# A change to a kernel

A Trainium2 kernel in raw Bass. Each change is traced through the code before it is run; then its result is given, and at the end why.

## The inputs

From the reference program:

~~~python
D_MODEL = 1024
BATCH = 1
SEQ = 256
DEPTH = 1
DEC_BATCH = 1
DEC_SEQ = 2048
PAST_LEN = 256
GRID_W = 64
GLA_HEADS = 4
GLA_DK = 64
GLA_DV = 128
GLA_LOWRANK = 16
GLA_GATE_NORM = 16.0
GLA_CHUNK = 64
ATT_HEADS = 8
ATT_KV_HEADS = 2
HEAD_DIM = 64
ROPE_AXIS_DIM = HEAD_DIM // 2
ROPE_THETA = 10000.0
Q_BLOCK = 128
D_FF = -(-8 * D_MODEL // (3 * 256)) * 256
N_MOD = 6
EPS = 1e-6
SPLIT_SIZES = (GLA_HEADS * GLA_DK, GLA_HEADS * GLA_DK, GLA_HEADS * GLA_DV, GLA_HEADS * GLA_DV,
               2 * GLA_LOWRANK, ATT_HEADS * HEAD_DIM, ATT_KV_HEADS * HEAD_DIM, ATT_KV_HEADS * HEAD_DIM)
D_IN_PROJ = sum(SPLIT_SIZES)
D_MIX = GLA_HEADS * GLA_DV + ATT_HEADS * HEAD_DIM
kernel_name = 'hybrid_gla_gqa_prefix_dit_step'
F32 = jnp.float32
_drawn_inputs = setup_inputs
def setup_inputs(seed: int = 0) -> dict:
    key = jax.random.key(seed)
    ks = jax.random.split(key, 24)
    nrm = jax.random.normal
    D = D_MODEL
    return {
        'x_prompt': nrm(ks[0], (BATCH, SEQ, D), F32),
        'x_sample': nrm(ks[1], (DEC_BATCH, DEC_SEQ, D), F32),
        'cache_k': nrm(ks[2], (DEC_BATCH, DEPTH, PAST_LEN, ATT_KV_HEADS, HEAD_DIM), F32),
        'cache_v': nrm(ks[3], (DEC_BATCH, DEPTH, PAST_LEN, ATT_KV_HEADS, HEAD_DIM), F32),
        'state_gla_fwd': nrm(ks[4], (DEC_BATCH, DEPTH, GLA_HEADS, GLA_DK, GLA_DV), F32),
        'state_gla_bwd': nrm(ks[5], (DEC_BATCH, DEPTH, GLA_HEADS, GLA_DK, GLA_DV), F32),
        'c': nrm(ks[6], (DEC_BATCH, D), F32),
        'c_ctx': nrm(ks[7], (D,), F32),
        'ada_w': nrm(ks[8], (DEPTH, D, N_MOD * D), F32) * D ** -0.5,
        'ada_b': nrm(ks[9], (DEPTH, N_MOD * D), F32) * 0.02,
        'norm1_g': 1.0 + 0.02 * nrm(ks[10], (DEPTH, D), F32),
        'norm2_g': 1.0 + 0.02 * nrm(ks[11], (DEPTH, D), F32),
        'w_in': nrm(ks[12], (DEPTH, D, D_IN_PROJ), F32) * D ** -0.5,
        'w_gk2': nrm(ks[13], (DEPTH, 2, GLA_LOWRANK, GLA_HEADS * GLA_DK), F32) * GLA_LOWRANK ** -0.5,
        'b_gk2': nrm(ks[14], (DEPTH, 2, GLA_HEADS * GLA_DK), F32) * 0.1,
        'gla_norm_g': 1.0 + 0.02 * nrm(ks[15], (DEPTH, GLA_DV), F32),
        'q_norm_g': 1.0 + 0.02 * nrm(ks[16], (DEPTH, HEAD_DIM), F32),
        'k_norm_g': 1.0 + 0.02 * nrm(ks[17], (DEPTH, HEAD_DIM), F32),
        'w_out': nrm(ks[18], (DEPTH, D_MIX, D), F32) * D_MIX ** -0.5,
        'w_ffn1': nrm(ks[19], (DEPTH, D, D_FF), F32) * D ** -0.5,
        'w_ffn3': nrm(ks[20], (DEPTH, D, D_FF), F32) * D ** -0.5,
        'w_ffn2': nrm(ks[21], (DEPTH, D_FF, D), F32) * D_FF ** -0.5,
        'final_g': 1.0 + 0.02 * nrm(ks[22], (D,), F32),
    }
def setup_inputs(seed=0):
    import zlib
    import numpy as np
    out = dict(_drawn_inputs(seed))
    spreads = {}
    factors = {'cache_k': 8.0,
     'cache_v': 8.0,
     'state_gla_fwd': 42.384,
     'state_gla_bwd': 41.289,
     'norm1_g': 3.301,
     'norm2_g': 12.319,
     'gla_norm_g': 7.974,
     'q_norm_g': 8.0,
     'k_norm_g': 8.142,
     'final_g': 7.956}
    for name, (base, spread) in spreads.items():
        noise = np.random.default_rng([zlib.crc32(name.encode()), seed]).standard_normal(out[name].shape)
        drawn = base * np.exp(spread * noise) if base else spread * noise
        out[name] = __import__('jax').numpy.asarray(drawn.astype(out[name].dtype))
    for name, factor in factors.items():
        out[name] = (out[name] * factor).astype(out[name].dtype)
    return out
~~~

## The kernel

This version passes the check below. Parts that the changes do not touch are left out, as marked.

~~~python
from contextlib import ExitStack
import numpy as np
import concourse.bass as bass
from concourse import mybir
F32 = mybir.dt.float32
F32R = mybir.dt.float32r
U32 = mybir.dt.uint32
ALU = mybir.AluOpType
ACT = mybir.ActivationFunctionType
AX = mybir.AxisListType
P = 128
D_MODEL = 1024
KC = D_MODEL // P
# ... lines 14 to 16 left out
N_LAT = T_LAT // P
N_CTX = T_CTX // P
NT = N_LAT + N_CTX
GH = 4
DK = 64
DV = 128
# ... lines 23 to 25 left out
HD = 64
D_GLA = 2 * GH * DK + 2 * GH * DV + 2 * LR
# ... lines 28 to 38 left out
def wait(eng, sem, value):
    if not (isinstance(value, int) and value <= 0):
        eng.wait_ge(sem, value)
class Step:
    def __init__(self, half, par, static):
        self.half, self.par, self.static = half, par, static
    def first(self, u):
        return self.static and 2 * self.half + self.par == u
    def at(self, off):
        t = 2 * self.half + self.par - off if self.static else self.half * 2 + (self.par - off)
        if self.static:
            return (t, t // 2, t % 2) if 0 <= t < NT else None
        return t, self.half + (self.par - off) // 2, (self.par - off) % 2
def steps(eng, depth, body):
    first = (depth + 2) // 2
    for u in range(2 * first):
        body(Step(u // 2, u % 2, True))
    with eng.Fori(first, N_LAT // 2) as i:
        for par in range(2):
            body(Step(i, par, False))
    for u in range(N_LAT, NT + depth):
        body(Step(u // 2, u % 2, True))
# ... lines 61 to 69 left out
class Phase:
# ... lines 71 to 75 left out
    def semaphores(self, names):
        new = [self.nc.alloc_semaphore(name=f"{self.name}_{n}") for n in names.split()]
        self.handles += new
        return new
# ... lines 80 to 82 left out
    def sb(self, name, shape, dt=F32):
        return self.stack.enter_context(self.nc.sbuf_tensor(f"{self.name}_{name}", shape, dt))
    def ps(self, name, cols=512):
        return self.stack.enter_context(self.nc.psum_tensor(f"{self.name}_{name}", [P, cols], F32))
def modulation(nc, g):
    NCH = N_MOD * D_MODEL // 512
    with ExitStack() as stack:
        ph = Phase(nc, stack, "mod")
        s = ph.s
        (s.rows, s.w0, s.w1, s.silu, s.tr, s.cT, s.acc, s.bias, s.out, s.back, s.mtr, s.mT, s.done) = ph.semaphores(
# ... lines 93 to 104 left out
        p_tr = ph.ps("p_tr")
        p_acc = [ph.ps("p_acc0"), ph.ps("p_acc1")]
        ada_w = g.ada_w.rearrange("l (k p) n -> p (l k) n", p=P)
        with nc.Block() as block:
# ... lines 109 to 128 left out
            def _(act):
                act.wait_ge(s.rows, 16 * 7)
                act.activation(srow[:, :], crow[:, :], ACT.Silu).then_inc(s.silu, 1)
            @block.tensor
            def _(pe):
                pe.wait_ge(s.silu, 1)
                pe.transpose(p_tr[:, 0:2 * KC], srow[:, :], g.ident[0:2 * KC, 0:2 * KC])
                pe.transpose(p_tr[:, 2 * KC:4 * KC], nrow[:, :], g.ident[0:2 * KC, 0:2 * KC]).then_inc(s.tr, 1)
                pe.wait_ge(s.cT, 1)
                def chunk(n, half, par):
                    pe.wait_ge(s.w[par], (half + 1) * 16)
# ... lines 140 to 149 left out
                pe.transpose(p_tr[:, 64:64 + 2 * N_MOD * KC], modr[:, :], g.ident[0:96, 0:96]).then_inc(s.mtr, 1)
            @block.vector
            def _(dve):
                dve.memset(g.neg_half[:, :], -0.5)
                dve.wait_ge(s.tr, 1)
                dve.tensor_copy(nT[:, :], p_tr[:, 2 * KC:4 * KC])
                dve.tensor_copy(cT[:, :], p_tr[:, 0:2 * KC]).then_inc(s.cT, 1)
# ... lines 157 to 162 left out
                dve.tensor_copy(modT[:, :, :, :], p_tr[:, 64:64 + 2 * N_MOD * KC].rearrange("p (c m k) -> p c m k", c=2, m=N_MOD)).then_inc(s.mT, 1)
# ... lines 164 to 166 left out
                        dve.scalar_tensor_tensor(g.lnp[:, n, c, 0, :], modT[:, c, 3 * n + 1, :], 1.0,
                                                 nT[:, n * KC:(n + 1) * KC], ALU.add, ALU.mult)
                        last = dve.tensor_copy(g.lnp[:, n, c, 1, :], modT[:, c, 3 * n, :])
                last.then_inc(s.done, 1)
                dve.wait_ge(s.done, 1)
# ... lines 172 to 184 stand in the diff
    def load(self, sp, T):
        t, half, par = T
        wait(sp, self.s.tr, t - 1)
        src = self.g.x_tile(t)
        sp.dma_start(self.x[:, par, :], src).then_inc([self.s.x0, self.s.x1][par], 16)
    def squares(self, act, T):
        t, half, par = T
        act.wait_ge([self.s.x0, self.s.x1][par], (half + 1) * 16)
        wait(act, self.s.sq, t)
        act.activation(self.junk[:, :], self.x[:, par, :], ACT.Square, accum_out=self.ss[:, par, :]).then_inc(self.s.sq, 1)
    def normalise(self, dve, T):
        t, half, par = T
        dve.wait_ge(self.s.sq, t + 1)
        dve.tensor_scalar(self.ms[:, par, :], self.ss[:, par, :], 1.0 / D_MODEL, EPS, ALU.mult, ALU.add).then_inc(self.s.ms, 1)
        dve.wait_ge(self.s.rstd, t + 1)
        dve.tensor_scalar(self.x[:, par, :], self.x[:, par, :], self.rstd[:, par, :], None, ALU.mult).then_inc(self.s.xn, 1)
    def root(self, pool, T):
        t, half, par = T
        pool.wait_ge(self.s.ms, t + 1)
        pool.tensor_tensor(self.rstd[:, par, :], self.ms[:, par, :], self.g.neg_half[:, 0:1], ALU.pow).then_inc(self.s.rstd, 1)
    def transpose(self, pe, T):
        t, half, par = T
        pe.wait_ge(self.s.xn, t + 1)
        wait(pe, self.s.hT, t)
        for k in range(KC):
            last = pe.transpose(self.p_tr[:, k * P:(k + 1) * P], self.x[:, par, k * P:(k + 1) * P], self.g.ident[:, :])
        last.then_inc(self.s.tr, 1)
# ... lines 212 to 230 stand in the diff
    def sp_part(sp):
        for k in range(n_k):
            wait(sp, s.w_lo, k - W_STAGES + 1)
            sp.dma_start(stage[:, k % W_STAGES, 0:cols], w_dram[k * P:(k + 1) * P, :]).then_inc(arrived[k % W_STAGES], 16)
    def act_part(act):
        for k in range(n_k):
            act.wait_ge(arrived[k % W_STAGES], 16 * (k // W_STAGES + 1))
            act.activation(w_hi[:, k, :], stage[:, k % W_STAGES, 0:cols], ACT.Copy).then_inc(s.w_hi, 1)
    def dve_part(dve):
        for k in range(n_k):
            dve.wait_ge(s.w_hi, k + 1)
            dve.tensor_tensor(w_lo[:, k, :], stage[:, k % W_STAGES, 0:cols], w_hi[:, k, :].bitcast(F32), ALU.subtract).then_inc(s.w_lo, 1)
    return sp_part, act_part, dve_part
def split_product(pe, out, parts, first, last):
    (ah, al), (bh, bl) = parts
    pe.matmul(out, ah, bh, start=first, stop=False)
    pe.matmul(out, ah, bl, start=False, stop=False)
    return pe.matmul(out, al, bh, start=False, stop=last)
# ... lines 249 to 251 left out
def attention_projection(nc, g):
    NH = AH + KVH
    with ExitStack() as stack:
        ph = Phase(nc, stack, "qkv")
        s = ph.s
        (s.gain, s.gmul, s.rope0, s.rope1, s.mq, s.mkv, s.eq, s.ekv, s.psq, s.ssh, s.msh, s.rsh, s.cs, s.qn, s.m1, s.m2,
         s.rot, s.hq, s.lo_q, s.hk, s.lo_k, s.vhi, s.vlo, s.ptr, s.eptr, s.eptk, s.qout0, s.qout1, s.cache) = ph.semaphores(
            "gain gmul rope0 rope1 mq mkv eq ekv psq ssh msh rsh cs qn m1 m2 rot hq lo_q hk lo_k vhi vlo ptr eptr eptk qout0 qout1 cache")
        fr = Front(ph, s, g, 0, s.mkv)
# ... lines 261 to 286 left out
        with nc.Block() as block:
            @block.sync
            def _(sp):
                q_g, k_g = g.q_norm_g, g.k_norm_g
                half = HD // 4
                with nc.allow_non_contiguous_dma(reason="gains"):
                    for n, gg in enumerate((q_g, k_g)):
                        sp.dma_start(gsrc[:, 2 * n, :], gg.to_broadcast([P, HD])).then_inc(s.gain, 16)
                        for a in range(2):
                            for h in range(2):
                                src = gg[:, (2 * a + 1 - h) * half:(2 * a + 2 - h) * half].to_broadcast([P, half])
                                sp.dma_start(gsrc[:, 2 * n + 1, (2 * a + h) * half:(2 * a + h + 1) * half], src).then_inc(s.gain, 16)
                def step(U):
                    if T := U.at(5):
                        t, hf, par = T
                        sp.wait_ge(s.eptr, t + 1)
                        sp.dma_start(g.qT_tile(t), qT[:, par].rearrange("p h q -> p (h q)").bitcast(F32)).then_inc([s.qout0, s.qout1][par], 16)
                        if cond_of(t):
                            r = (t - N_LAT) * P
                            sp.dma_start(g.new_k[r:r + P, :], rot[:, par, AH:NH, :].rearrange("p h d -> p (h d)")).then_inc(s.cache, 16)
                            sp.dma_start(g.new_v[r:r + P, :], qkv[:, par, NH * HD:D_ATT]).then_inc(s.cache, 16)
# ... lines 308 to 313 stand in the diff
                    if U.first(1):
                        w_sp(sp)
# ... lines 316 to 321 stand in the diff
                def step(U):
                    if T := U.at(3):
                        t, hf, par = T
                        act.wait_ge(s.mq, t + 1)
                        wait(act, s.vlo, t - 1)
                        act.activation(qkv[:, par, 0:NQ], p_q[par][:, :], ACT.Copy).then_inc(s.eq, 1)
                        act.wait_ge(s.mkv, t + 1)
                        act.activation(qkv[:, par, NQ:D_ATT], p_kv[:, 0:D_ATT - NQ], ACT.Copy).then_inc(s.ekv, 1)
# ... lines 330 to 333 left out
                    if T := U.at(4):
                        t, hf, par = T
                        act.wait_ge(s.ptr, t + 1)
                        if isinstance(t, int) and t < 2:
# ... lines 338 to 340 left out
                        act.activation(qT[:, par], p_t[:, 0:AH * P].rearrange("p (h q) -> p h q", h=AH), ACT.Copy).then_inc(s.eptr, 1)
                        kt = key_tile(t)
                        col = kt * P
                        act.activation(g.keysT[:, :, :, bass.ds(col, P)],
                                       p_t[:, AH * P:(AH + 4) * P].rearrange("p (g a q) -> p g a q", g=KVH, a=2), ACT.Copy).then_inc(s.eptk, 1)
                    if T := U.at(0):
                        fr.squares(act, T)
                    if T := U.at(1):
                        fr.modulate(act, T)
                    if U.first(1):
                        w_act(act)
                steps(act, 4, step)
                act.wait_ge(s.eptk, NT)
            @block.vector
            def _(dve):
# ... lines 356 to 361 left out
                def step(U):
                    if T := U.at(3):
# ... lines 364 to 377 left out
                        dve.tensor_tensor(v_here[:, :, HD:2 * HD], src, v_here[:, :, 0:HD].bitcast(F32), ALU.subtract).then_inc(s.vlo, 1)
# ... lines 379 to 389 left out
                        dve.tensor_tensor(qhl[:, :, 1, :], rot[:, par, 0:AH, :], qhl[:, :, 0, :].bitcast(F32), ALU.subtract).then_inc(s.lo_q, 1)
                        dve.wait_ge(s.hk, t + 1)
                        dve.tensor_tensor(khl[:, :, 2, :], rot[:, par, AH:NH, :], khl[:, :, 0, :].bitcast(F32), ALU.subtract).then_inc(s.lo_k, 1)
# ... lines 393 to 423 left out
            def _(pe):
                def step(U):
# ... lines 426 to 440 left out
                    if T := U.at(2):
                        t, hf, par = T
                        pe.wait_ge(s.split, t + 1)
# ... lines 444 to 456 left out
def attention(nc, g):
# ... lines 458 to 464 left out
    FULL = T_LAT // ROW
# ... lines 466 to 469 left out
    with ExitStack() as stack:
        ph = Phase(nc, stack, "att")
# ... lines 472 to 527 left out
            def step(self, e, j, v, i0, n, turn, load=None):
                S = Names()
                S.now = (e, j) if e is not None else None
                S.load = load
                S.low, S.val, S.fin = self.done[1], self.done[0], None
                S.early = self.pieces(v, i0, n) if n and (e is None or e.nds == 1) else []
                S.turn = (v, self.item(s.aux, v.n + 1)) if turn else None
                S.turn_sums = (self.out, self.item(s.oo, self.out.n + 1)) if self.out is not None else None
                if self.fin is not None:
                    S.fin = (self.fin, self.item(s.rec, self.fin.n + 1))
                S.max = self.pieces(v, i0, n) if n and not S.early else []
                S.store = self.store
                self.store, self.out = self.out, self.fin
                self.fin = S.val[0] if S.val is not None and S.val[1] == S.val[0].nds - 1 else None
                self.done = [self.done[1], self.done[2], S.now]
                return S
# ... lines 544 to 569 left out
        with nc.Block() as block:
            @block.sync
            def _(sp):
                for t in range(2):
                    sp.dma_start(ckr[:, t].rearrange("p g d -> p (g d)"), g.cache_k[t * P:(t + 1) * P, :]).then_inc(s.ck, 16)
                    sp.dma_start(cvr[:, t].rearrange("p g d -> p (g d)"), g.cache_v[t * P:(t + 1) * P, :]).then_inc(s.cv, 16)
                def load(v):
                    src = g.qT_tile(v.qt)[:, v.kv * ROW:(v.kv + 1) * ROW]
                    sp.dma_start(qa[:, v.q, :].bitcast(F32), src).then_inc(s.q[v.q], 16)
                    sp.dma_start(qb[0:HD, v.q, :].bitcast(F32), src[0:HD, :]).then_inc(s.q[v.q], 16)
                def step(S):
                    if S.load is not None:
                        n = S.load.n
                        wait(sp, s.st, of(n - Q_SLOTS + 1).g0 if isinstance(n, int) and n >= Q_SLOTS else (n - Q_SLOTS + 1) * NS)
                        load(S.load)
                schedule(sp, step)
# ... lines 586 to 616 left out
            def _(pe):
# ... lines 618 to 625 left out
                def piece(v, i, item):
# ... lines 627 to 635 left out
                    else:
                        h0 = 2 * (i - G4 * FULL if v.nds > 1 else i)
# ... lines 638 to 642 left out
                def step(S):
# ... lines 644 to 679 left out
                    if S.val:
                        b, j = S.val
                        pe.wait_ge(s.lo, b.g0 + (j + 1))
# ... lines 683 to 698 left out
            def _(act):
                act.wait_ge(s.ctr, 1)
                for t in range(2):
                    act.activation(g.keysT[:, :, :, (N_LAT + t) * P:(N_LAT + t + 1) * P],
                                   p_s[0][:, t * 512:(t + 1) * 512].rearrange("p (g a q) -> p g a q", g=KVH, a=2), ACT.Copy).then_inc(s.cte, 1)
                def step(S):
                    if S.turn:
# ... lines 706 to 708 left out
                        act.activation(qb[HD:P, v.q, :], bank[HD:P, :], ACT.Copy).then_inc(s.aux, 1)
                    if S.fin:
# ... lines 711 to 713 left out
                        act.activation(osb[:, :], p_o[b.kv][HD:P, :], ACT.Copy).then_inc(s.osb, 1)
                    if S.now:
# ... lines 716 to 718 left out
                        wait(act, s.lo, e.g0 + (j - SLOTS_P + 1))
# ... lines 720 to 728 left out
                        act.activation(thi[:, sl, :], prob[:, sl, :], ACT.Copy).then_inc(s.hi, 1)
                schedule(act, step)
            @block.vector
            def _(dve):
# ... lines 733 to 744 left out
                for t in range(2):
                    v_here = g.vals[:, (N_LAT + t) * KVH:(N_LAT + t + 1) * KVH, :]
                    dve.tensor_tensor(v_here[:, :, HD:2 * HD], cvr[:, t], v_here[:, :, 0:HD].bitcast(F32), ALU.subtract)
                    last = dve.tensor_tensor(ckp[:, t, :, 2, :], ckr[:, t], ckp[:, t, :, 0, :].bitcast(F32), ALU.subtract)
                last.then_inc(s.ckl, 1)
                dve.wait_ge(s.zero, 1)
                def piece(v, i, item):
# ... lines 752 to 758 left out
                    else:
                        h0 = 2 * (i - G4 * FULL if v.nds > 1 else i)
                        dve.tensor_reduce(mx[:, v.kv, h0:h0 + 2, FULL], bank[:, :].rearrange("p (h k) -> p h k", h=2), AX.X, ALU.max).then_inc(s.mx, 1)
# ... lines 762 to 766 left out
                def step(S):
                    for p in S.early:
                        piece(*p)
                    if S.low:
                        b, j = S.low
                        sl = b.step_no[j] % SLOTS_P
                        dve.wait_ge(s.hi, b.g0 + (j + 1))
                        dve.tensor_tensor(tlo[:, sl, :], prob[:, sl, :], thi[:, sl, :].bitcast(F32), ALU.subtract).then_inc(s.lo, 1)
                    if S.turn_sums:
# ... lines 776 to 778 left out
                        if not (isinstance(b.qt, int) and b.qt == 0):
# ... lines 780 to 794 left out
                        piece(*p)
                schedule(dve, step)
def gla_projection(nc, g):
    NB = 4
    BW = D_GLA // NB
# ... lines 800 to 809 stand in the diff
        out = ph.sb("out", [P, 2, D_GLA])
        p_b = [ph.ps(f"p_b{j}") for j in range(NB)]
        w_sp, w_act, w_dve = load_split_weights(ph, s, g.w_in[0, :, 0:D_GLA], KC, D_GLA, w_hi, w_lo, stage)
        def evacuate(eng, copy, T, banks):
            t, hf, par = T
            for j in banks:
                eng.wait_ge(b[j], t + 1)
                if not (isinstance(t, int) and t < 2):
                    eng.wait_ge(o[par], hf * 16)
                copy(out[:, par, j * BW:(j + 1) * BW], p_b[j][:, 0:BW]).then_inc(e[j], 1)
        with nc.Block() as block:
# ... lines 821 to 874 stand in the diff
                            wait(pe, e[j], t)
# ... lines 876 to 886 stand in the diff
    NG = 2 * GH * DK
    with ExitStack() as stack:
        ph = Phase(nc, stack, "gs")
        s = ph.s
        (s.const, s.wgz, s.lr0, s.lr1, s.in0, s.in1, s.v0, s.v1, s.lrp, s.lrT, s.gk, s.ab, s.ex1, s.ln, s.mn, s.gate, s.cum, s.dec,
         s.e1, s.e2, s.e3, s.edec, s.qs, s.qt, s.kt, s.ke, s.tq, s.tk, s.u, s.etq, s.etk, s.scan, s.ub, s.out0, s.out1,
         s.init, s.z, s.fin) = ph.semaphores(
            "const wgz lr0 lr1 in0 in1 v0 v1 lrp lrT gk ab ex1 ln mn gate cum dec e1 e2 e3 edec qs qt kt ke tq tk u etq etk scan ub out0 out1 init z fin")
# ... lines 895 to 905 left out
        e1 = ph.sb("e1", [P, GH, 2, DK])
        e2 = ph.sb("e2", [P, GH, 2, DK])
        e3 = ph.sb("e3", [P, GH, 2, DK])
# ... lines 909 to 922 left out
        with nc.Block() as block:
            @block.sync
            def _(sp):
# ... lines 926 to 934 left out
                def step(U):
                    if T := U.at(4):
                        t, hf, par = T
                        sp.wait_ge(s.etq, t + 1)
                        sp.wait_ge(s.etk, t + 1)
                        sp.dma_start(g.qkT_tile(t), qkT[:, par].rearrange("p h a q -> p (h a q)")).then_inc(s.out[par], 16)
                    if T := U.at(0):
                        t, hf, par = T
                        wait(sp, s.lrp, t - 1)
                        sp.dma_start(lr[:, par, :], g.proj_tile(t)[:, LR0:D_GLA]).then_inc(s.low[par], 16)
                    if T := U.at(2):
                        t, hf, par = T
                        wait(sp, s.u, t - 1)
                        sp.dma_start(vin[:, par, :], g.proj_tile(t)[:, V0:V0 + GH * DV]).then_inc(s.vin[par], 16)
                steps(sp, 4, step)
                sp.wait_ge(s.out0, 16 * (NT // 2))
                sp.wait_ge(s.out1, 16 * (NT // 2))
                sp.wait_ge(s.scan, 2 * GH * NT)
# ... lines 953 to 955 left out
            def _(pool):
                pool.memset(wg[:, :, :, :], 0.0).then_inc(s.wgz, 1)
                def step(U):
                    if T := U.at(2):
                        t, hf, par = T
                        pool.wait_ge(s.inp[par], (hf + 1) * 16)
                        pool.wait_ge(s.e3, t + 1)
                        wait(pool, s.u, t)
                        pool.tensor_tensor(ke[:, :, :, :], bc(qk[:, par, GH * DK:V0].rearrange("p (h d) -> p h d", h=GH), 2, 2),
                                           e3[:, :, :, :], ALU.mult).then_inc(s.ke, 1)
                steps(pool, 4, step)
            @block.tensor
            def _(pe):
                pe.wait_ge(s.const, 16 * 6)
                def step(U):
# ... lines 971 to 976 left out
                    if T := U.at(2):
                        t, hf, par = T
                        pe.wait_ge(s.gate, t + 1)
                        wait(pe, s.e3, t)
# ... lines 981 to 1022 left out
            def _(act):
                def step(U):
# ... lines 1025 to 1029 left out
                    if T := U.at(2):
# ... lines 1031 to 1035 left out
                        act.activation(e1[:, :, :, :], r3(p_inc), ACT.Exp, scale=1.0 / 16).then_inc(s.e1, 1)
                        act.activation(e2[:, :, :, :], r3(p_inc), ACT.Exp, scale=-1.0 / 16).then_inc(s.e2, 1)
                        act.activation(e3[:, :, :, :], r3(p_exc), ACT.Exp, scale=1.0 / 16).then_inc(s.e3, 1)
# ... lines 1039 to 1121 left out
def gla_outputs(nc, g):
    with ExitStack() as stack:
        ph = Phase(nc, stack, "go")
# ... lines 1125 to 1136 left out
        sq = ph.sb("sq", [P, GH, DV])
        ss = ph.sb("ss", [P, GH])
        ms = ph.sb("ms", [P, GH])
# ... lines 1140 to 1146 left out
        p_b = ph.ps("p_b")
# ... lines 1148 to 1162 left out
                def step(U):
                    if T := U.at(4):
                        t, hf, par = T
                        sp.wait_ge(s.et, t + 1)
                        sp.dma_start(g.mix_tile(tile_at(t))[:, 0:GH * P], mT[:, par, :]).then_inc(s.st[par], 16)
                    if T := U.at(0):
                        t, hf, par = T
                        wait(sp, s.o, t - 1)
                        src = g.qkT_tile(tile_at(t)).rearrange("p (h a c q) -> p h a c q", h=GH, a=2, c=2)
                        for c in range(2):
                            sp.dma_start(qp[:, par, :, 3 * c, :], src[:, :, 0, c, :]).then_inc(s.qk[par], 16)
                        sp.dma_start(kT[:, par], g.qkT_tile(tile_at(t)).rearrange("p (h a q) -> p h a q", h=GH, a=2)[:, :, 1, :]).then_inc(s.qk[par], 16)
                        wait(sp, s.sg, t - 1)
                        sp.dma_start(vo[:, par, :], g.proj_tile(tile_at(t))[:, V0:V0 + 2 * GH * DV]).then_inc(s.vo[par], 16)
# ... lines 1177 to 1183 left out
            def _(pool):
                pool.wait_ge(s.const, 32)
                def step(U):
                    if T := U.at(2):
                        t, hf, par = T
                        pool.wait_ge(s.ms, t + 1)
                        pool.tensor_tensor(rs[:, :], ms[:, :], g.neg_half[:, 0:GH], ALU.pow).then_inc(s.rs, 1)
                    if T := U.at(1):
                        t, hf, par = T
                        pool.wait_ge(s.sg, t + 1)
                        wait(pool, s.mix, t)
                        pool.tensor_tensor(gg[:, :, :], sg[:, :, :], bc(gg_[:, :], 1, GH), ALU.mult).then_inc(s.gg, 1)
                steps(pool, 4, step)
# ... lines 1197 to 1300 left out
def output_projection(nc, g):
    with ExitStack() as stack:
        ph = Phase(nc, stack, "op")
# ... lines 1304 to 1317 left out
        x1 = ph.sb("x1", [P, 2, D_MODEL])
        xn = ph.sb("xn", [P, D_MODEL])
        junk = ph.sb("junk", [P, D_MODEL])
        ss = ph.sb("ss", [P, 1])
        ms = ph.sb("ms", [P, 1])
        rstd = ph.sb("rstd", [P, 1])
        hT = ph.sb("hT", [P, 2, KC, P])
# ... lines 1325 to 1327 left out
        with nc.Block() as block:
# ... lines 1329 to 1332 left out
                def step(U):
                    if T := U.at(0):
                        t, hf, par = T
                        wait(sp, s.mlo, t - 1)
                        sp.dma_start(m[:, par].rearrange("p k q -> p (k q)"), g.mix_tile(t)).then_inc(s.m[par], 16)
                        wait(sp, s.r, t - 1)
                        sp.dma_start(x[:, par, :], g.x_tile(t)).then_inc(s.x[par], 16)
                    if T := U.at(3):
                        t, hf, par = T
                        sp.wait_ge(s.r, t + 1)
                        sp.dma_start(g.x1_tile(t), x1[:, par, :]).then_inc(s.xs[par], 16)
                    if U.first(1):
                        w_sp(sp)
# ... lines 1346 to 1349 left out
            def _(pool):
                def step(U):
                    if T := U.at(2):
                        t, hf, par = T
                        pool.wait_ge(s.ms, t + 1)
                        pool.tensor_tensor(rstd[:, :], ms[:, :], g.neg_half[:, 0:1], ALU.pow).then_inc(s.rstd, 1)
                    if T := U.at(4):
                        t, hf, par = T
                        pool.wait_ge(s.hT, t + 1)
                        pool.dma_start(g.h2_tile(t), hT[:, par]).then_inc(s.hs[par], 16)
                steps(pool, 4, step)
                for par in range(2):
                    pool.wait_ge(s.hs[par], 16 * (NT // 2))
# ... lines 1363 to 1386 left out
            def _(act):
                def step(U):
# ... lines 1389 to 1393 left out
                    if T := U.at(2):
# ... lines 1395 to 1397 left out
                        act.activation(junk[:, :], x1[:, par, :], ACT.Square, accum_out=ss[:, :]).then_inc(s.sq, 1)
                    if T := U.at(3):
                        t, hf, par = T
                        act.wait_ge(s.tr, t + 1)
# ... lines 1402 to 1407 left out
                        last.then_inc(s.hT, 1)
# ... lines 1409 to 1412 left out
            def _(dve):
                dve.wait_ge(s.gates, 32)
                def step(U):
                    if T := U.at(0):
                        t, hf, par = T
                        dve.wait_ge(s.mhi, t + 1)
                        dve.tensor_tensor(mlo[:, par], m[:, par], mhi[:, par].bitcast(F32), ALU.subtract).then_inc(s.mlo, 1)
                    if T := U.at(2):
# ... lines 1421 to 1431 left out
                        dve.tensor_tensor(x1[:, par, :], y[:, :], x[:, par, :], ALU.add).then_inc(s.r, 1)
                        dve.wait_ge(s.sq, t + 1)
                        dve.tensor_scalar(ms[:, :], ss[:, :], 1.0 / D_MODEL, EPS, ALU.mult, ALU.add).then_inc(s.ms, 1)
                        dve.wait_ge(s.rstd, t + 1)
                        wait(dve, s.tr, t)
                        dve.tensor_scalar(xn[:, :], x1[:, par, :], rstd[:, :], None, ALU.mult).then_inc(s.xn, 1)
# ... lines 1438 to 1440 left out
def feed_forward(nc, g):
    BT = 512
    BTT = BT // P
# ... lines 1444 to 1448 left out
    with ExitStack() as stack:
        ph = Phase(nc, stack, "ff")
        s = ph.s
        (s.w0, s.w1, s.w_hi, s.w_lo, s.h0, s.h1, s.h_hi, s.h_lo, s.fing, s.x, s.a, s.used, s.silu, s.mul, s.ghi, s.glo,
         s.y, s.gt, s.res, s.sq, s.ms, s.rs, s.fin, s.out) = ph.semaphores(
# ... lines 1454 to 1465 left out
        x1 = ph.sb("x1", [P, BTT, D_MODEL])
# ... lines 1467 to 1469 left out
        ms = ph.sb("ms", [P, BTT])
# ... lines 1471 to 1491 left out
        def h_source(b, k):
            return x1[:, k // 2, k % 2 * BT:(k % 2 + 1) * BT] if isinstance(b, int) and b == 0 else hs[:, k % 2, 0:width(b)]
        def h_rows(i):
            return range(2 * (i - 1), 2 * i) if 1 <= i <= KC // 2 else ()
        with nc.Block() as block:
            @block.sync
            def _(sp):
                def load_h(b, k):
                    if isinstance(b, int) and b == 0:
                        sp.dma_start(x1[:, k // 2, k % 2 * BT:(k % 2 + 1) * BT], g.h2_rows(b, k, BT)).then_inc([s.h0, s.h1][k % 2], 16)
                        return
                    wait(sp, s.h_lo, b * KC + (k - 1))
                    sp.dma_start(hs[:, k % 2, 0:width(b)], g.h2_rows(b, k, width(b))).then_inc([s.h0, s.h1][k % 2], 16)
                for k in range(KC):
                    load_h(0, k)
                def body(b):
# ... lines 1508 to 1512 left out
                    def down(i, n, k0, k1, par, item, pair):
# ... lines 1514 to 1518 left out
                        if not (isinstance(b, int) and b == N_LB):
# ... lines 1520 to 1525 left out
            def _(pool):
                pool.dma_start(fing[:, :], g.final_g.rearrange("(a n) -> a n", a=1).to_broadcast([P, D_MODEL])).then_inc(s.fing, 16)
                def body(b):
                    nt = width(b) // P
                    wait(pool, s.out, b * (16 * BTT))
                    if isinstance(b, int) and b == 0:
                        pool.wait_ge(s.h_lo, KC)
                    pool.dma_start(x1[:, 0:nt, :], g.x1_rows(b, width(b))).then_inc(s.x, 16)
                    pool.dma_start(gate[:, :], g.gate2(b)).then_inc(s.x, 16)
                    for t in range(nt):
                        pool.wait_ge(s.ms, b * BTT + (t + 1))
                        pool.tensor_tensor(rs[:, t:t + 1], ms[:, t:t + 1], g.neg_half[:, 0:1], ALU.pow).then_inc(s.rs, 1)
                    for t in range(nt):
                        pool.wait_ge(s.fin, b * BTT + (t + 1))
                        pool.dma_start(g.y_rows(b, t), x1[:, t, :]).then_inc(s.out, 16)
                blocks(pool, body)
                pool.wait_ge(s.out, 16 * NT)
            @block.tensor
            def _(pe):
                def body(b):
                    bt = width(b)
                    nt = bt // P
                    def up(f, par, item, pair):
# ... lines 1549 to 1555 stand in the diff
                                c = slice((j * KC + k) * P, (j * KC + k + 1) * P)
                                last = split_product(pe, bank[2 * par + j][:, 0:bt], ((whi[:, par, c], wlo[:, par, c]),
                                                     (hhi[:, k, 0:bt], hlo[:, k, 0:bt])), k == 0, k == KC - 1)
                            last.then_inc(s.used if j else s.a, 1)
                    def down(i, n, k0, k1, par, item, pair):
# ... lines 1561 to 1565 left out
                        for k, t in order:
                            c = slice((k - k0) * HN, (k - k0 + 1) * HN)
                            q = slice(t * P, (t + 1) * P)
                            last = split_product(pe, bank[4 * (1 - n) + t][:, :], ((ghi[:, k, q], glo[:, k, q]),
# ... lines 1570 to 1576 left out
            def weights_high(act, par, item, pair, cols):
                act.wait_ge(s.w[par], pair * 32 + 32)
                wait(act, s.used, item - 1)
                act.activation(whi[:, par, 0:cols], ws[:, par, 0:cols], ACT.Copy).then_inc(s.w_hi, 1)
            def weights_low(dve, par, item, pair, cols):
                dve.wait_ge(s.w_hi, item + 1)
                dve.tensor_tensor(wlo[:, par, 0:cols], ws[:, par, 0:cols], whi[:, par, 0:cols].bitcast(F32), ALU.subtract).then_inc(s.w_lo, 1)
            @block.scalar
            def _(act):
                def h_high(b, k):
                    act.wait_ge([s.h0, s.h1][k % 2], b * (KC // 2 * 16) + (KC // 2 if isinstance(b, int) and b == 0 else k // 2 + 1) * 16)
                    act.activation(hhi[:, k, 0:width(b)], h_source(b, k), ACT.Copy).then_inc(s.h_hi, 1)
                for k in range(KC):
                    h_high(0, k)
                def squares(b):
                    for t in range(width(b) // P):
                        act.wait_ge(s.res, b * (2 * BTT) + (width(b) // P + t + 1))
                        wait(act, s.sq, b * BTT + t)
                        act.activation(sil[:, :, :].rearrange("p a n -> p (a n)"), x1[:, t, :], ACT.Square, accum_out=ss[:, t:t + 1]).then_inc(s.sq, 1)
# ... lines 1596 to 1599 left out
                def body(b):
                    def up(f, par, item, pair):
                        weights_high(act, par, item, pair, 2 * KC * P)
                        if isinstance(f, int) and f == 0:
                            return
                        if isinstance(f, int) and f == 1 and not (isinstance(b, int) and b == 0):
                            act.wait_ge(s.glo, b * NF)
                            squares(b - 1)
                            act.wait_ge(s.sq, b * BTT)
                        silu(b, f - 1, 1 - par)
                    def down(i, n, k0, k1, par, item, pair):
# ... lines 1611 to 1613 left out
                        if not (isinstance(b, int) and b == N_LB):
# ... lines 1615 to 1622 left out
            def _(dve):
                def h_low(b, k):
                    dve.wait_ge(s.h_hi, b * KC + (k + 1))
                    dve.tensor_tensor(hlo[:, k, 0:width(b)], h_source(b, k), hhi[:, k, 0:width(b)].bitcast(F32), ALU.subtract).then_inc(s.h_lo, 1)
                for k in range(KC):
                    h_low(0, k)
                def residual(b, n):
                    nt = width(b) // P
                    cols = slice(n * HN, (n + 1) * HN)
                    for t in range(nt):
                        done = b * (2 * BTT) + (n * nt + t)
                        if t < nt - 1:
                            dve.wait_ge(s.y, b * (2 * (BTT - 1)) + (n * (nt - 1) + t + 1))
                        else:
                            dve.wait_ge(s.used, b * ITEMS + (NF + (n + 1) * (len(DOWN) // 2)))
                        wait(dve, s.res, done)
                        dve.tensor_tensor(tmp[:, :], bank[4 * (1 - n) + t][:, :], gate[:, cols], ALU.mult).then_inc(s.gt, 1)
                        dve.wait_ge(s.gt, done + 1)
                        dve.tensor_tensor(x1[:, t, cols], x1[:, t, cols], tmp[:, :], ALU.add).then_inc(s.res, 1)
                def final_norm(b):
                    for t in range(width(b) // P):
                        done = b * BTT + t
                        dve.wait_ge(s.sq, done + 1)
                        dve.tensor_scalar(ms[:, t:t + 1], ss[:, t:t + 1], 1.0 / D_MODEL, EPS, ALU.mult, ALU.add).then_inc(s.ms, 1)
                        dve.wait_ge(s.rs, done + 1)
                        dve.scalar_tensor_tensor(x1[:, t, :], x1[:, t, :], rs[:, t:t + 1], fing[:, :], ALU.mult, ALU.mult).then_inc(s.fin, 1)
                def gated(b, f, par):
# ... lines 1650 to 1654 left out
                    hi = ghi[:, bass.ds(f, 1), 0:bt].rearrange("p o q -> p (o q)")
                    lo = glo[:, bass.ds(f, 1), 0:bt].rearrange("p o q -> p (o q)")
                    dve.tensor_copy(hi, sil[:, par, 0:bt]).then_inc(s.ghi, 1)
                    dve.wait_ge(s.ghi, b * NF + (f + 1))
                    dve.tensor_tensor(lo, sil[:, par, 0:bt], hi.bitcast(F32), ALU.subtract).then_inc(s.glo, 1)
                def body(b):
                    def up(f, par, item, pair):
                        weights_low(dve, par, item, pair, 2 * KC * P)
                        begin = isinstance(f, int) and not (isinstance(b, int) and b == 0)
# ... lines 1664 to 1667 left out
                        if not (isinstance(f, int) and f == 0):
                            gated(b, f - 1, 1 - par)
                    def down(i, n, k0, k1, par, item, pair):
# ... lines 1671 to 1673 left out
                        if not (isinstance(b, int) and b == N_LB):
# ... lines 1675 to 1685 left out
def hybrid_block(nc, a, outs, consts):
    with ExitStack() as top:
# ... lines 1688 to 1698 left out
        def scratch(name, shape, dt=F32):
            return nc.dram_tensor(name, shape, dt, kind="Internal").ap()
        g.mod_d = scratch("mod_d", (2, N_MOD * D_MODEL))
        qT_d = scratch("qT_d", (NT, P, AH * P))
        mix_d = scratch("mix_d", (NT, P, KC * P))
        proj_d = scratch("proj_d", (NT * P, D_GLA))
        qkT_d = scratch("qkT_d", (NT, P, 2 * GH * P))
        x1_d = scratch("x1_d", (NT * P, D_MODEL))
        h2_d = scratch("h2_d", (KC, P, NT * P))
        def tile_of(d):
            return lambda t: d[bass.ds(t, 1)].rearrange("o p n -> (o p) n")
# ... lines 1710 to 1715 stand in the diff
        g.x_tile = rows_of(a["x_sample"][0], a["x_prompt"][0])
        g.h2_tile = lambda t: h2_d[:, :, bass.ds(t * P, P)].rearrange("k p q -> p k q")
        g.h2_rows = lambda b, k, n: h2_d[k, :, bass.ds(b * 512, n)]
        g.x1_rows = lambda b, n: x1_d[bass.ds(b * 512, n), :].rearrange("(t p) n -> p t n", p=P)
        y_tile = rows_of(y_sample[0], y_prompt[0])
        g.y_rows = lambda b, t: y_tile(b * 4 + t)
        def gate2(b):
            c = 1 if isinstance(b, int) and b == T_LAT // 512 else 0
# ... lines 1724 to 1735 left out
        with ExitStack() as gla:
            g.states = gla.enter_context(nc.sbuf_tensor("states", [P, SLOTS, GH, DV], F32))
            g.decay = gla.enter_context(nc.sbuf_tensor("decay", [P, GH, NT * 2], F32))
# ... lines 1739 to 1745 left out
def _constants():
# ... lines 1747 to 1751 left out
    half = HD // 4
    inv = (np.float32(10000.0) ** (-np.arange(0, 2 * half, 2, dtype=np.float32) / np.float32(2 * half))).astype(np.float32)
# ... lines 1754 to 1756 left out
    rope = np.zeros((NT * P, 2, 2, 2, half), np.float32)
# ... lines 1758 to 1762 left out
    return [np.eye(P, dtype=np.float32), tri, ind, bits, rope.reshape(NT * P, 2 * HD)]
# ... lines 1764 to 1783 left out
~~~

## The check

Each version is built for the chip and then run in the instruction-level simulator with its race detector on. The run must end, and the outputs must be finite and agree with the reference within bounds. A version can fail by a data race, a semaphore race, a deadlock, NaN or inf, wrong values, a read of memory that it has not written, or a refusal by the build. The simulator fills memory that was never written with NaN and refuses most reads of bytes that still belong to an earlier tile.

## Change 1, to the kernel above

~~~diff
--- before.py
+++ after.py
@@ -172,13 +172,14 @@
 class Front:
     def __init__(self, ph, s, g, norm, used):
         self.s, self.g, self.norm, self.used = s, g, norm, used
-        (s.x0, s.x1, s.sq, s.ms, s.rstd, s.xn, s.tr, s.hT, s.hi, s.split) = ph.semaphores("x0 x1 sq ms rstd xn tr hT hi split")
+        (s.x0, s.x1, s.sq, s.ms, s.rstd, s.xn, s.tr, s.hT, s.hi, s.split, s.kept0, s.kept1) = ph.semaphores(
+            "x0 x1 sq ms rstd xn tr hT hi split kept0 kept1")
         self.x = ph.sb("x", [P, 2, D_MODEL])
         self.junk = ph.sb("junk", [P, D_MODEL])
         self.ss = ph.sb("ss", [P, 2, 1])
         self.ms = ph.sb("ms", [P, 2, 1])
         self.rstd = ph.sb("rstd", [P, 2, 1])
-        self.hT = ph.sb("hT", [P, KC, P])
+        self.hT = ph.sb("hT", [P, 2, KC, P])
         self.hi = ph.sb("hi", [P, 2, KC, P], F32R)
         self.lo = ph.sb("lo", [P, 2, KC, P], F32R)
         self.p_tr = ph.ps("p_tr", 1024)
@@ -212,19 +213,25 @@
     def modulate(self, act, T):
         t, half, par = T
         act.wait_ge(self.s.tr, t + 1)
-        wait(act, self.s.split, t)
+        wait(act, self.s.split, t - 1)
+        if not (isinstance(t, int) and t < 2):
+            act.wait_ge([self.s.kept0, self.s.kept1][par], half * 16)
         c = cond_of(t)
         for k in range(KC):
-            last = act.activation(self.hT[:, k, :], self.p_tr[:, k * P:(k + 1) * P], ACT.Identity,
+            last = act.activation(self.hT[:, par, k, :], self.p_tr[:, k * P:(k + 1) * P], ACT.Identity,
                                   bias=self.g.lnp[:, self.norm, c, 1, k:k + 1], scale=self.g.lnp[:, self.norm, c, 0, k:k + 1])
         last.then_inc(self.s.hT, 1)
+    def keep(self, sp, T):
+        t, half, par = T
+        sp.wait_ge(self.s.hT, t + 1)
+        sp.dma_start(self.g.hT_tile(t), self.hT[:, par].rearrange("p k q -> p (k q)")).then_inc([self.s.kept0, self.s.kept1][par], 16)
     def split(self, dve, T):
         t, half, par = T
         dve.wait_ge(self.s.hT, t + 1)
         wait(dve, self.used, t - 1)
-        dve.tensor_copy(self.hi[:, par], self.hT[:, :, :]).then_inc(self.s.hi, 1)
+        dve.tensor_copy(self.hi[:, par], self.hT[:, par]).then_inc(self.s.hi, 1)
         dve.wait_ge(self.s.hi, t + 1)
-        dve.tensor_tensor(self.lo[:, par], self.hT[:, :, :], self.hi[:, par].bitcast(F32), ALU.subtract).then_inc(self.s.split, 1)
+        dve.tensor_tensor(self.lo[:, par], self.hT[:, par], self.hi[:, par].bitcast(F32), ALU.subtract).then_inc(self.s.split, 1)
 def load_split_weights(ph, s, w_dram, n_k, cols, w_hi, w_lo, stage):
     (s.w0, s.w1, s.w2, s.w3, s.w_hi, s.w_lo) = ph.semaphores("w0 w1 w2 w3 w_hi w_lo")
     arrived = [s.w0, s.w1, s.w2, s.w3]
@@ -308,6 +315,8 @@
                     if T := U.at(0):
                         fr.load(sp, T)
                     if T := U.at(2):
+                        fr.keep(sp, T)
+                    if T := U.at(2):
                         t, hf, par = T
                         wait(sp, s.cs, t - 1)
                         sp.dma_start(rope[:, par].rearrange("p a d -> p (a d)"), g.rope_tile(t)).then_inc([s.rope0, s.rope1][par], 16)
@@ -316,6 +325,8 @@
                 steps(sp, 5, step)
                 sp.wait_ge(s.qout0, 16 * (NT // 2))
                 sp.wait_ge(s.qout1, 16 * (NT // 2))
+                sp.wait_ge(s.kept0, 16 * (NT // 2))
+                sp.wait_ge(s.kept1, 16 * (NT // 2))
                 sp.wait_ge(s.cache, 16 * 2 * N_CTX)
             @block.scalar
             def _(act):
@@ -800,10 +811,12 @@
     with ExitStack() as stack:
         ph = Phase(nc, stack, "gp")
         s = ph.s
-        (s.b0, s.b1, s.b2, s.b3, s.e0, s.e1, s.e2, s.e3, s.o0, s.o1) = ph.semaphores(
-            "b0 b1 b2 b3 e0 e1 e2 e3 o0 o1")
+        (s.b0, s.b1, s.b2, s.b3, s.e0, s.e1, s.e2, s.e3, s.o0, s.o1, s.h0, s.h1, s.hi, s.split) = ph.semaphores(
+            "b0 b1 b2 b3 e0 e1 e2 e3 o0 o1 h0 h1 hi split")
         b, e, o = [s.b0, s.b1, s.b2, s.b3], [s.e0, s.e1, s.e2, s.e3], [s.o0, s.o1]
-        fr = Front(ph, s, g, 0, b[NB - 1])
+        h = ph.sb("h", [P, 2, KC, P])
+        hi = ph.sb("hi", [P, 2, KC, P], F32R)
+        lo = ph.sb("lo", [P, 2, KC, P], F32R)
         w_hi = ph.sb("w_hi", [P, KC, D_GLA], F32R)
         w_lo = ph.sb("w_lo", [P, KC, D_GLA], F32R)
         stage = ph.sb("stage", [P, W_STAGES, D_GLA])
@@ -821,54 +834,49 @@
             @block.sync
             def _(sp):
                 def step(U):
-                    if T := U.at(3):
+                    if T := U.at(2):
                         t, hf, par = T
                         for j in range(NB):
                             sp.wait_ge(e[j], t + 1)
                         sp.dma_start(g.proj_tile(t), out[:, par, :]).then_inc(o[par], 16)
                     if T := U.at(0):
-                        fr.load(sp, T)
+                        t, hf, par = T
+                        wait(sp, s.split, t - 1)
+                        sp.dma_start(h[:, par].rearrange("p k q -> p (k q)"), g.hT_tile(t)).then_inc([s.h0, s.h1][par], 16)
                     if U.first(1):
                         w_sp(sp)
-                steps(sp, 3, step)
+                steps(sp, 2, step)
                 for par in range(2):
                     sp.wait_ge(o[par], 16 * (NT // 2))
             @block.scalar
             def _(act):
                 def step(U):
                     if T := U.at(0):
-                        fr.squares(act, T)
+                        t, hf, par = T
+                        act.wait_ge([s.h0, s.h1][par], (hf + 1) * 16)
+                        wait(act, b[NB - 1], t - 1)
+                        act.activation(hi[:, par], h[:, par], ACT.Copy).then_inc(s.hi, 1)
                     if T := U.at(1):
-                        fr.modulate(act, T)
-                    if T := U.at(2):
                         evacuate(act, lambda a, c: act.activation(a, c, ACT.Copy), T, (0, 2))
                     if U.first(1):
                         w_act(act)
-                steps(act, 3, step)
+                steps(act, 2, step)
             @block.vector
             def _(dve):
                 def step(U):
                     if T := U.at(0):
-                        fr.normalise(dve, T)
+                        t, hf, par = T
+                        dve.wait_ge(s.hi, t + 1)
+                        dve.tensor_tensor(lo[:, par], h[:, par], hi[:, par].bitcast(F32), ALU.subtract).then_inc(s.split, 1)
                     if T := U.at(1):
-                        fr.split(dve, T)
-                    if T := U.at(2):
                         evacuate(dve, dve.tensor_copy, T, (1, 3))
                     if U.first(1):
                         w_dve(dve)
-                steps(dve, 3, step)
-            @block.gpsimd
-            def _(pool):
-                def step(U):
-                    if T := U.at(0):
-                        fr.root(pool, T)
-                steps(pool, 3, step)
+                steps(dve, 2, step)
             @block.tensor
             def _(pe):
                 def step(U):
                     if T := U.at(1):
-                        fr.transpose(pe, T)
-                    if T := U.at(2):
                         t, hf, par = T
                         pe.wait_ge(s.split, t + 1)
                         for j in range(NB):
@@ -876,11 +884,11 @@
                             for k in range(KC):
                                 if isinstance(t, int) and t == 0 and j == 0:
                                     pe.wait_ge(s.w_lo, k + 1)
-                                last = split_product(pe, p_b[j][:, 0:BW], ((fr.hi[:, par, k], fr.lo[:, par, k]),
+                                last = split_product(pe, p_b[j][:, 0:BW], ((hi[:, par, k], lo[:, par, k]),
                                                      (w_hi[:, k, j * BW:(j + 1) * BW], w_lo[:, k, j * BW:(j + 1) * BW])),
                                                      k == 0, k == KC - 1)
                             last.then_inc(b[j], 1)
-                steps(pe, 3, step)
+                steps(pe, 2, step)
 def slot_of(chunk, ctx):
     return LAT_SLOTS + 1 + chunk if ctx else chunk + 1
 def gla_states(nc, g):
@@ -1549,7 +1557,8 @@
                         pe.wait_ge(s.w_lo, item + 1)
                         if isinstance(f, int) and f == 0:
                             pe.wait_ge(s.h_lo, b * KC + KC)
-                            wait(pe, s.res, b * (2 * BTT))
+                        if isinstance(f, int) and f < 2:
+                            wait(pe, s.res, b * (2 * BTT) - (2 - 2 * f))
                         wait(pe, s.glo, b * NF + (f - 1))
                         for j in range(2):
                             for k in range(KC):
@@ -1710,6 +1719,7 @@
         def rows_of(lat, ctx):
             return lambda t: ctx[(t - N_LAT) * P:(t - N_LAT + 1) * P, :] if cond_of(t) else lat[bass.ds(t * P, P), :]
         g.qT_tile, g.mix_tile, g.qkT_tile = tile_of(qT_d), tile_of(mix_d), tile_of(qkT_d)
+        g.hT_tile = tile_of(scratch("hT_d", (NT, P, KC * P)))
         g.proj_tile = lambda t: proj_d[bass.ds(t * P, P), :]
         g.rope_tile = lambda t: d_rope[bass.ds(t * P, P), :]
         g.x1_tile = lambda t: x1_d[bass.ds(t * P, P), :]
~~~

### Trace

1. The hunks, in order.
 - `Front.__init__`: adds semaphores `kept0`, `kept1`; `hT` grows from [P, KC, P] to [P, 2, KC, P].
 - `modulate`, new `keep`, `split`: `hT` is indexed by `par`; the wait on `split` goes from `t` to `t - 1`; a wait on `kept[par]` is added; `keep` stores `hT` to DRAM.
 - Sync part of `attention_projection`: `keep` at offset 2, before the rope load, plus two final waits.
 - `gla_projection` names: `Front` goes; `h`, `hi`, `lo` and semaphores `h0 h1 hi split` arrive.
 - `gla_projection` engine parts: depth 3 becomes 2; sync loads `h`, scalar makes `hi`, vector makes `lo`, evacuation moves from offset 2 to 1, matmuls move from offset 2 to 1, and the gpsimd block goes.
 - Matmul operands: `fr.hi`/`fr.lo` become `hi`/`lo`.
 - `feed_forward` `up` on tensor: the wait on `res` is split over f = 0 and f = 1.
 - `hybrid_block`: adds `g.hT_tile` over DRAM `hT_d` (NT, P, KC*P).

2. `hT` reuse in the qkv phase. Could tile t overwrite a slot still in use? For t = 6, par 0, half 3, `wait(act, self.s.split, t - 1)` asks for 5 splits, tiles 0 to 4. Tile 4 was the last reader of slot 0 on the vector side. The store side asks `kept0 >= 48`, which is the stores of tiles 0, 2 and 4. Both readers of slot 0 are finished. The store of tile 6 is issued after `sp.wait_ge(self.s.hT, t + 1)`, itself after the 48, so one DMA at a time is in flight on `kept0`. The Trainium skill's DMA page warns about two in flight on one semaphore; that does not occur here. In the dynamic loop at offset 1, par 0 gives `half = i - 1` and t = 2i - 1, par 1, which matches t // 2.

3. Does `keep` close a cycle on the sync queue? At step u it waits for `hT >= u - 1`, from scalar step u - 1, tile u - 2. That step needs `x` of tile u - 1 (loaded by sync at step u - 1), the transpose of tile u - 2, and `kept` of tile u - 4 (sync step u - 2). All are issued earlier. The rope load for tile u - 2 now sits behind `keep`, but the printed reordering only delays it behind `hT` of the same tile; the rope consumer's lines are left out. The weight load is at step 1, before the first `keep` at step 2. No cycle shows in the printed lines. NT = 18, so each final wait is 144, nine stores of 16. It closes.

4. Space. The qkv phase grows by 4096 bytes per partition; its allocations are left out, so no total can be formed. The gp phase loses x, junk and one 4 KiB `hT` and gains an 8 KiB `h`, so it shrinks.

5. Who writes `hT_d` before gp reads it? `keep` writes all 18 tiles and the sync queue waits for them. The call order of the phases is in lines left out. Both phases used norm 0 and the same `x_tile`, so the data are the same quantity with the same [P, k, q] layout.

6. gp buffers. `h[par]` at tile t is loaded after `wait(sp, s.split, t - 1)`: tile t - 2 has been subtracted, and the subtraction followed the scalar copy through `s.hi`. `hi[par]` is rewritten after `b[3] >= t - 1`, so the products of tile t - 2 are finished; `lo[par]` follows through `s.hi >= t + 1`. PE waits `split >= t + 1`. The operands are SBUF tensors and each engine may reach them. The overlaps are ordered.

7. gp start, run by hand. The question is whether the weight path still runs before something needs its result, because evacuation moved one step earlier and `U.first(1)` did not move.
 Scalar, step 0: `U.at(0)` gives tile 0: waits `h0 >= 16`, writes `hi`, inc `s.hi` to 1. `U.at(1)` gives t = -1, None. `U.first(1)` is false.
 Vector, step 0: waits `s.hi >= 1`, writes `lo`, `split` becomes 1. Nothing else.
 Sync, step 0 loads tile 0; step 1 loads tile 1 (`t - 1 = 0`, no wait) and runs `w_sp`, whose first W_STAGES loads need no `w_lo`.
 Scalar, step 1: `U.at(0)` is tile 1, which passes with `b[3] >= 0` skipped. Then `U.at(1)` returns (0, 0, 0), a non-empty tuple and therefore true, so `evacuate(act, ..., T, (0, 2))` runs and its first line is `eng.wait_ge(b[j], t + 1)`, that is `b[0] >= 1`.
 Only after that call comes `if U.first(1): w_act(act)`.

8. Who raises `b[0]`? PE at step 1, tile 0: `pe.wait_ge(s.split, 1)` passes. With t == 0 and j == 0 it meets `pe.wait_ge(s.w_lo, k + 1)`, for k = 0 `w_lo >= 1`. `last.then_inc(b[j], 1)` comes only after k = 7, so `w_lo` must reach 8.
 `w_lo` is raised only in `dve_part`, after `dve.wait_ge(s.w_hi, k + 1)`. `w_hi` is raised only in `act_part`, which is `w_act`, queued behind the scalar wait on `b[0]`.
 The cycle is: scalar waits `b[0] >= 1`; PE waits `w_lo >= 1`; vector would need `w_hi >= 1`; `w_hi` comes from the scalar instructions behind that wait.
 Vector has its own copy: at step 1 its `evacuate(dve, ..., T, (1, 3))` waits `b[1] >= 1` ahead of `w_dve(dve)`, so it does not even reach the weight part.

9. Could an engine pass its waits? The Trainium skill's TensorE page describes ScalarE and VectorE as strict FIFO queues, and each engine follows its own instruction stream, so `w_act` cannot overtake the wait. The PE wait on `w_lo` also stands ahead of its first product. Before the change, evacuation of tile 0 was at offset 2, step 2, after the weight part at step 1; the diff removes that gap. In the qkv phase the corresponding scalar step 1 runs only `modulate` for tile 0 before `w_act`, and the transposes it needs do not touch the weights, so that phase stays clear.

10. `feed_forward`. With BTT = 4, f = 0 waits `res >= 8b - 2` and f = 1 waits `8b`. `residual` at n = 1 reads `bank[0 + t]`; t = 0, 1 bring the block's count to 6, freeing banks 0 and 1, which f = 0 uses if par is 0; t = 2, 3 bring it to 8, freeing banks 2 and 3 for f = 1. For b = 0 the values -2 and 0 are skipped by `wait`. The counts match the banks. The vector lines that issue the residual at f = 0 are left out, but gp comes to a stop regardless of them.

11. Weighing. The qkv changes and the gp buffer reuse are ordered, and the residual counts match. The fault is the weight conversion left behind the evacuation of tile 0 in `gla_projection`. It depends on no timing: scalar, vector and PE all stop at tile 0 on every schedule, before any gp output is stored. The forecast is a deadlock.

Verdict before the run: it deadlocks (chance of passing: 2 in 100).

### Result

The version deadlocked.

~~~text
DeadlockException: Deadlock detected!
simulate(): machine quiescent with 62 timeline(s) still parked — deadlock:
  core 0 I-6276: parked on SemWait { wait: SyncWait { sync_type: semaphore, id: 119, ant_name: Some("gp_w_lo"), wait_mode: sem_ge_imm, wait_value: Some(1), wait_reg: None }, receive_overhead_ns: 0 }
  core 0 I-6379: parked on SemWait { wait: SyncWait { sync_type: semaphore, id: 100, ant_name: Some("gp_b0"), wait_mode: sem_ge_imm, wait_value: Some(1), wait_reg: None }, receive_overhead_ns: 8 }
  core 0 I-6486: parked on SemWait { wait: SyncWait { sync_type: semaphore, id: 101, ant_name: Some("gp_b1"), wait_mode: sem_ge_imm, wait_value: Some(1), wait_reg: None }, receive_overhead_ns: 7 }
[cut]
~~~

## Trying a fix

Steps 7 and 8 of the trace found this. The wait for `gp_w_lo` at 1 is the sync engine's, inside `w_sp` at k = 4, `gp_b0` at 1 the scalar engine's and `gp_b1` at 1 the vector engine's. Both `w_act` and `w_dve` must precede the evacuation of tile 0.

~~~diff
--- before.py
+++ after.py
@@ -857,8 +857,8 @@
                         wait(act, b[NB - 1], t - 1)
                         act.activation(hi[:, par], h[:, par], ACT.Copy).then_inc(s.hi, 1)
+                    if U.first(1):
+                        w_act(act)
                     if T := U.at(1):
                         evacuate(act, lambda a, c: act.activation(a, c, ACT.Copy), T, (0, 2))
-                    if U.first(1):
-                        w_act(act)
                 steps(act, 2, step)
             @block.vector
@@ -869,8 +869,8 @@
                         dve.wait_ge(s.hi, t + 1)
                         dve.tensor_tensor(lo[:, par], h[:, par], hi[:, par].bitcast(F32), ALU.subtract).then_inc(s.split, 1)
+                    if U.first(1):
+                        w_dve(dve)
                     if T := U.at(1):
                         evacuate(dve, dve.tensor_copy, T, (1, 3))
-                    if U.first(1):
-                        w_dve(dve)
                 steps(dve, 2, step)
             @block.tensor
~~~

At step 1 both engines finish tile 1's operands, which need only its load, and then convert the weights. `w_lo` can reach 8, the products of tile 0 finish, and the evacuation waits are met. No count or buffer changes. The deadlock may have hidden a later fault: the `res` split in `feed_forward` rests partly on left-out lines, though its printed counts match the banks. A pass is likely. Chance of passing: 88 in 100.

The patched version passed the check.

The run confirms that the swap of two blocks on two queues ends the deadlock; the patched version was not run on a chip. It cures the fault and keeps the whole change. The evacuation of tile 0 waits for nothing new, since `b[0]` and `b[1]` rise only after the eight `w_lo` increments. The `res` split in `feed_forward` passed, but no run tested it alone.

## Why change 1 failed

The deciding rule comes from the code: an engine cannot raise a semaphore from instructions that stand behind its own wait until that wait is met, so a wait that needs those instructions, directly or through another engine, is never met. Before the change, `evacuate` ran at offset 2, so tile 0 reached it at step 2, after the weights of step 1. A chip would hang too (not run): the Trainium skill's TensorE page calls the ScalarE and VectorE queues strict FIFO.

The trace in hindsight. Steps 7 and 8 decided it, and the message shows the waits on `b[0]` and `b[1]` that step 8 derived. One detail of step 9 is false: in the qkv phase, scalar step 1 does not run only `modulate` for tile 0 before `w_act`, since `fr.squares` for tile 1 stands ahead of both. Its printed waits, on the `x` load and on `sq`, do not touch the weights, so the conclusion of step 9 stands.

Left-out lines carry part of step 3 (the rope consumer), step 4 (the qkv space), step 5 (the phase order) and step 10 (where the residual is issued). The failing run stopped in gp and left the later gp buffer reuse and the `res` split untested. The patched version keeps all of these, and its pass settles them for the checker only.

To carry over. When a change shortens a software pipeline, compare on each engine's queue the step of every one-time block with the first step that waits for its result, directly or through another engine. The block must stand ahead of that wait; if both fall in one step, their printed order decides.
